# A change to a kernel

A Trainium2 kernel in Tile. Each change is traced through the code before it is run; then its result is given, and at the end why.

## The inputs

From the reference program:

~~~python
D_MODEL = 2048
BATCH = 1
SEQ = 256
DEPTH = 1
MLSTM_HEADS = 8
MLSTM_QK_DIM = 128
MLSTM_V_DIM = 256
MLSTM_QK_WIDTH = MLSTM_HEADS * MLSTM_QK_DIM
MLSTM_V_WIDTH = MLSTM_HEADS * MLSTM_V_DIM
CHUNK = 64
CONV_WIDTH = D_MODEL
CONV_GROUPS = 16
CONV_K = 3
EPS = 1e-6
SPLIT_WIDTHS = (
    MLSTM_QK_WIDTH, MLSTM_QK_WIDTH,
    MLSTM_V_WIDTH, MLSTM_V_WIDTH, MLSTM_V_WIDTH,
    MLSTM_HEADS, MLSTM_HEADS,
    CONV_WIDTH, CONV_WIDTH, CONV_WIDTH, CONV_WIDTH,
    D_MODEL, D_MODEL,
)
IN_WIDTH = sum(SPLIT_WIDTHS)
kernel_name = "hybrid_mlstm_shortconv_gated_block"
_drawn_inputs = setup_inputs
def setup_inputs(seed: int = 0) -> dict:
    key = jax.random.key(seed)
    ks = jax.random.split(key, 16)
    d = D_MODEL
    nrm = jax.random.normal
    x = nrm(ks[0], (BATCH, SEQ, d), jnp.float32)
    c = nrm(ks[1], (BATCH, d), jnp.float32)
    norm1_w = 1.0 + 0.05 * nrm(ks[2], (DEPTH, d), jnp.float32)
    w_ada = 0.3 * d ** -0.5 * nrm(ks[3], (DEPTH, d, 3 * d), jnp.float32)
    b_ada = 0.02 * nrm(ks[4], (DEPTH, 3 * d), jnp.float32)
    w_in = d ** -0.5 * nrm(ks[5], (DEPTH, d, IN_WIDTH), jnp.float32)
    b_in = 0.02 * nrm(ks[6], (DEPTH, IN_WIDTH), jnp.float32)
    offs = _split_offsets()
    f_off = offs[6]
    b_in = b_in.at[:, f_off:f_off + MLSTM_HEADS].add(jnp.linspace(3.0, 6.0, MLSTM_HEADS, dtype=jnp.float32))
    conv_w = CONV_K ** -0.5 * nrm(ks[7], (DEPTH, CONV_K, CONV_WIDTH), jnp.float32)
    headnorm_w = 1.0 + 0.05 * nrm(ks[8], (DEPTH, MLSTM_V_WIDTH), jnp.float32)
    w_proj_a = MLSTM_V_WIDTH ** -0.5 * nrm(ks[9], (DEPTH, MLSTM_V_WIDTH, d), jnp.float32)
    w_proj_b = CONV_WIDTH ** -0.5 * nrm(ks[10], (DEPTH, CONV_WIDTH, d), jnp.float32)
    w_out = d ** -0.5 * nrm(ks[11], (DEPTH, d, d), jnp.float32)
    normf_w = 1.0 + 0.05 * nrm(ks[12], (d,), jnp.float32)
    return {"x": x, "c": c, "norm1_w": norm1_w, "w_ada": w_ada, "b_ada": b_ada,
            "w_in": w_in, "b_in": b_in, "conv_w": conv_w, "headnorm_w": headnorm_w,
            "w_proj_a": w_proj_a, "w_proj_b": w_proj_b, "w_out": w_out, "normf_w": normf_w}
def setup_inputs(seed=0):
    import zlib
    import numpy as np
    out = dict(_drawn_inputs(seed))
    spreads = {}
    factors = {'norm1_w': 5.51, 'b_ada': 4.959, 'headnorm_w': 200.0}
    for name, (base, spread) in spreads.items():
        noise = np.random.default_rng([zlib.crc32(name.encode()), seed]).standard_normal(out[name].shape)
        drawn = base * np.exp(spread * noise) if base else spread * noise
        out[name] = __import__('jax').numpy.asarray(drawn.astype(out[name].dtype))
    for name, factor in factors.items():
        out[name] = (out[name] * factor).astype(out[name].dtype)
    return out
~~~

## The kernel

This version passes the check below. Parts that the changes do not touch are left out, as marked.

~~~python
from collections import deque
from contextlib import ExitStack
import concourse.bass as bass
import concourse.tile as tile
from concourse import mybir
from concourse._compat import with_exitstack
F32 = mybir.dt.float32
F32R = mybir.dt.float32r
AF = mybir.ActivationFunctionType
ALU = mybir.AluOpType
PSUM = bass.MemoryType.PSUM
S, D, NH, DK, DV = 256, 2048, 8, 128, 256
EPS = 1e-6
VW = DV + 2
OFF = {"qk": 0, "v": 2048, "o": 4096, "z": 6144, "if": 8192, "u": 8208, "B": 10256, "C": 12304,
       "zb": 14352, "gA": 16400, "gB": 18448}
COLS = ["n1", "b_shift", "b_scale", "b_gate", "qk", "gA", "gB", "u", "B", "C", "zb", "cw0", "cw1", "cw2"]
COL = {n: 16 * i for i, n in enumerate(COLS)}
NCOL = 16 * len(COLS) + 1
ROWS = ["c", "v", "o", "z", "hn", "nf"]
SEGMENTS = [("qk", 0, 1), ("v", 0, 1), ("o", 0, 2), ("z", 0, 3), ("gA", 0, 5), ("v", 1, 7), ("o", 2, 9),
            ("qk", 1, 16), ("z", 3, 16), ("o", 9, 16), ("v", 7, 16), ("gA", 5, 16)]
ADA = (2.0, 0.82, 0.45)
FEATURE = ("qk", "gA")
KEEP = 4
WARM = (9, 16)
TAIL = ((0, 512), (1024, 512), (512, 256), (1536, 256), (768, 256), (1792, 256))
def units():
    for grp, k0, k1 in SEGMENTS:
        for k in range(k0, k1):
            for half in range(2):
                yield ("outer", grp, k, half)
    for i in range(2):
        yield ("if", "if", i, 0)
    for j in range(4):
        for i in range(8):
            yield ("inner", "gB", j, i)
    for j in range(4):
        for grp in ("u", "C", "B", "zb"):
            for i in range(8):
                yield ("inner", grp, j, i)
    for j in range(4):
        for grp in ("yA", "yB"):
            for i in range(8):
                yield ("inner", grp, j, i)
    for k in range(16):
        for half in range(2):
            yield ("out", "out", k, half)
UNITS = list(units())
def alt(x):
    return x.rearrange("p (a n) -> p n a", a=2)
def unwoven(x):
    return x.rearrange("p b (n a) -> p b a n", a=2)
def halves(x):
    return x.rearrange("p b (a n) -> p b a n", a=2)
@with_exitstack
def body(ctx: ExitStack, tc: tile.TileContext, wu, wa, xT_d, x_d, cols_d, rows_d, out_d):
    nc = tc.nc
    act, dve, pool, pe, sync = nc.scalar, nc.vector, nc.gpsimd, nc.tensor, nc.sync
    slots = ctx.enter_context(tc.tile_pool(name="slots", bufs=1))
    wp = ctx.enter_context(tc.tile_pool(name="wp", bufs=1))
    ps = ctx.enter_context(tc.tile_pool(name="ps", bufs=2, space=PSUM))
    dram = ctx.enter_context(tc.tile_pool(name="dram", bufs=1, space=bass.MemoryType.DRAM))
    ctx.enter_context(tc.manual_schedule())
    RAW, AB, HL, HD = 6, 4, 3, 2
    def slot(tag, shape, name, dt=F32):
        return slots.tile(shape, dt, name=name, tag=tag)
    def psum(tag, name):
        return ps.tile([128, 2, 512], F32, name=name, tag=tag)
    def bcast_row(name, lo=0, n=D):
        return bass.AP(tensor=rows_d.tensor, offset=rows_d.offset + ROWS.index(name) * D + lo, ap=[[0, 128], [1, n]])
    cols = slot("cols", [128, NCOL], "cols")
    ident = slot("ident", [128, 128], "ident")
    ones = slot("ones", [128, 128], "ones")
    eps_c = slot("eps", [128, 1], "eps_c")
    dummy = slot("dummy", [128, 1], "dummy")
    def col(name, i, n=1):
        return cols[:, COL[name] + i:COL[name] + i + n]
    c_b = slot("cb", [128, D], "c_b")
    xT = slot("s2", [128, 16, S], "xT")
    c_row = slot("s3", [128, D], "c_row")
    dve.memset(ones, 1.0)
    dve.memset(c_row[:, 0:1024], 0.0)
    pool.memset(c_row[:, 1024:2048], 0.0)
    dve.memset(dummy, 1.0)
    dve.memset(eps_c, EPS)
    for i in range(4):
        sync.dma_start(xT[:, 4 * i:4 * i + 4, :], xT_d[:, 4 * i:4 * i + 4, :])
        if i == 0:
            sync.dma_start(c_row[0:1, :], rows_d[ROWS.index("c"):ROWS.index("c") + 1, :])
    sync.dma_start(cols, cols_d)
    pool.affine_select(ident, ones, pattern=[[-1, 128]], compare_op=ALU.is_equal, fill=0.0, base=0,
                       channel_multiplier=1)
    identr = slot("identr", [NH, NH], "identr", F32R)
    NU = len(UNITS)
    pieces = [(part, k, half) for k in range(16) for part in (1, 0) for half in range(2)]
    pieces += [(2, k, half) for k in range(16) for half in range(2)]
    stream = []
    at = [0.0] * 4
    for n in range(4, len(pieces)):
        at.append(ADA[0] if n == 4 else at[-1] + 1.0 / ADA[1 if pieces[n][0] < 2 else 2])
    nxt = 0
    for u in range(NU):
        v = max(u - HD, 0)
        need = 4 * (UNITS[v][2] + 1) if UNITS[v][0] == "outer" else 64
        while nxt < len(pieces) and (at[nxt] <= u or nxt < need):
            stream.append(("a", nxt))
            nxt += 1
        stream.append(("w", u))
    raw, head, rest, ada = {}, {}, {}, {}
    state = {"issued": 0, "done": 0, "w": 0, "a": 0, "now": 0}
    def issue():
        while state["issued"] < len(stream):
            what, n = stream[state["issued"]]
            if what == "w":
                if n >= state["w"] + RAW:
                    return
                raw[n] = wp.tile([128, 1024], F32, name=f"raw{n}", tag="raw", bufs=RAW)
                sync.dma_start(raw[n], wu[n])
            else:
                if n >= state["a"] + AB:
                    return
                ada[n] = wp.tile([128, 1024], F32, name=f"ada{n}", tag="ada", bufs=AB)
                part, k, half = pieces[n]
                sync.dma_start(ada[n], wa[part, k, half])
            state["issued"] += 1
    issue()
    act.activation(dummy, dummy, AF.Silu)
    warm = psum("a", "warm")
    def keep_warm(n):
        for _ in range(n):
            pe.matmul(warm[:, 0, 0:128], lhsT=ones, rhs=ones, start=True, stop=True)
    keep_warm(WARM[0])
    cps = []
    for i in range(2):
        cp = psum("g", f"c{i}")
        cps.append(cp)
        for b in range(2):
            lo = 1024 * i + 512 * b
            pe.matmul(cp[:, b, :], lhsT=ones, rhs=c_row[:, lo:lo + 512], start=True, stop=True)
    ssq = psum("a", "ssq")[:, 0, 0:S]
    sqs = [slot(f"s{4 + i}", [128, 4, S], f"sq{i}") for i in range(4)]
    def square(i):
        act.activation(sqs[i], xT[:, 4 * i:4 * i + 4, :], AF.Square)
    def silu_c(j):
        act.activation(c_b[:, 1024 * j:1024 * j + 1024], cps[j].rearrange("p a n -> p (a n)"), AF.Silu)
    def sum_squares(sq, first, last):
        n = sq.shape[1]
        for b in range(n):
            pe.matmul(ssq, lhsT=ones, rhs=sq[:, b, :], start=first and b == 0, stop=last and b == n - 1)
    square(0)
    square(1)
    silu_c(0)
    dve.tensor_tensor(sqs[0], sqs[0], sqs[1], op=ALU.add)
    dve.tensor_tensor(sqs[0][:, 0:2, :], sqs[0][:, 0:2, :], sqs[0][:, 2:4, :], op=ALU.add)
    sum_squares(sqs[0][:, 0:2, :], True, False)
    square(2)
    sum_squares(sqs[2], False, False)
    square(3)
    sum_squares(sqs[3], False, True)
    silu_c(1)
    act.activation(dummy, ones[:, 0:1], AF.Sqrt)
    rstd_b = wp.tile([128, S], F32, name="rstd_b", tag="drest", bufs=2)
    act.activation(rstd_b, ssq, AF.Sqrt, bias=eps_c, scale=1.0 / D)
    act.activation(identr, ident[0:NH, 0:NH], AF.Copy)
    keep_warm(WARM[1])
    bs1 = slot("bs1", [128, 16], "bs1")
    hH = slot("s0", [128, 16, S], "hH", F32R)
    hL = slot("s1", [128, 16, S], "hL", F32R)
    acc = slot("acc", [128, 3, 16, 2], "acc")
    ab = slot("ab", [128, 2, 16], "ab")
    gate = slot("gate", [128, 16], "gate")
    blocks = deque()
    def make_h(k):
        while blocks and blocks[0][1] <= k:
            k0 = blocks.popleft()[1]
            xk, b = xT[:, k0, :], ab[:, 1, k0:k0 + 1]
            act.activation(hH[:, k0, :], xk, AF.Identity, bias=b)
            dve.scalar_tensor_tensor(hL[:, k0, :], xk, b, hH[:, k0, :].bitcast(F32), op0=ALU.add, op1=ALU.subtract)
    def ada_piece(n):
        part, k, half = pieces[n]
        t = ada.pop(n)
        dve.scalar_tensor_tensor(t, t, 1.0, c_b[:, half * 1024:half * 1024 + 1024], op0=ALU.mult, op1=ALU.mult,
                                 accum_out=acc[:, part, k, half:half + 1])
        if n == 0:
            dve.tensor_scalar(bs1, cols[:, COL["b_scale"]:COL["b_scale"] + 16], 1.0, None, op0=ALU.add)
        if n == 2:
            dve.reciprocal(rstd_b, rstd_b)
        if part == 0 and half == 1:
            a, b = ab[:, 0, k:k + 1], ab[:, 1, k:k + 1]
            dve.scalar_tensor_tensor(a, acc[:, 1, k, 0:1], bs1[:, k:k + 1], acc[:, 1, k, 1:2], op0=ALU.add, op1=ALU.add)
            dve.tensor_tensor(a, a, col("n1", k), op=ALU.mult)
            dve.scalar_tensor_tensor(xT[:, k, :], xT[:, k, :], a, rstd_b, op0=ALU.mult, op1=ALU.mult)
            dve.scalar_tensor_tensor(b, acc[:, 0, k, 0:1], col("b_shift", k), acc[:, 0, k, 1:2], op0=ALU.add, op1=ALU.add)
            blocks.append((state["now"], k))
            if k == 0:
                split_head(0, 0)
                make_h(0)
                split_head(0, 1)
        if n == len(pieces) - 1:
            dve.tensor_tensor(gate, acc[:, 2, :, 0], acc[:, 2, :, 1], op=ALU.add)
            dve.tensor_tensor(gate, gate, cols[:, COL["b_gate"]:COL["b_gate"] + 16], op=ALU.add)
    keepH, keepL = {}, {}
    def split_head(n, half):
        if half == 0:
            head[n] = wp.tile([128, 1024], F32R, name=f"wh{n}", tag="wh", bufs=HL)
        act.activation(head[n][:, 512 * half:512 * half + 512], raw[n][:, 512 * half:512 * half + 512], AF.Copy)
    def split(n):
        kind, grp, k, half = UNITS[n]
        if kind == "out" and k >= 16 - KEEP:
            i = (k - (16 - KEEP)) * 2 + half
            head[n], rest[n] = keepH[i], keepL[i]
        else:
            if n:
                head[n] = wp.tile([128, 1024], F32R, name=f"wh{n}", tag="wh", bufs=HL)
            if kind != "if":
                rest[n] = wp.tile([128, 1024], F32R, name=f"wl{n}", tag="wl", bufs=HL)
        r = raw.pop(n)
        if n:
            act.activation(head[n], r, AF.Copy)
        if kind == "if":
            hv = head[n].rearrange("p (k c) -> p k c", k=8)[:, :, 64:128]
            rv = r.rearrange("p (k c) -> p k c", k=8)[:, :, 64:128]
            dve.tensor_tensor(hv, rv, hv.bitcast(F32), op=ALU.subtract)
            return
        dve.tensor_tensor(rest[n], r, head[n].bitcast(F32), op=ALU.subtract)
    def advance(upto):
        while state["done"] < len(stream):
            what, n = stream[state["done"]]
            if what == "w":
                if n > upto:
                    return
                split(n)
                state["w"] = n + 1
            else:
                ada_piece(n)
                state["a"] = n + 1
            state["done"] += 1
            issue()
    def mm_feature(tiles, w, j, sH, sL, k, first, last):
        wH, wL = w
        nb = 4 * len(tiles)
        def block(x):
            return x[k // 4][:, k % 4, :] if isinstance(x, list) else x[:, k, :]
        passes = ((wH, sH, first, False), (wH, sL, False, False), (wL, sH, False, last))
        for w, h, st, en in passes:
            for b in range(nb):
                o = tiles[b // 4].rearrange("p a (b n) -> p (a b) n", b=2)[:, b % 4, :]
                pe.matmul(o, lhsT=w[:, j + 128 * b:j + 128 * b + 128], rhs=alt(block(h)), start=st and b % 2 == 0,
                          stop=en and b % 2 == 1, skip_group_check=True)
    def stationary(a, k, t):
        return a[:, k, 128 * t:128 * t + 128] if a is hH or a is hL else a[:, k, t:S:2]
    def mm_token(o, w, c0, aH, aL, k, t, first, last, banks=(0, 1)):
        wH, wL = w
        for a, ww, st, en in ((aH, wH, first, False), (aH, wL, False, False), (aL, wH, False, last)):
            for b in banks:
                pe.matmul(o[:, b, :], lhsT=stationary(a, k, t), rhs=alt(ww[:, c0 + 512 * b:c0 + 512 * b + 512]),
                          start=st, stop=en, skip_group_check=True)
    ml = {}
    fillers = deque()
    later = deque()
    def run_fillers(n):
        for _ in range(min(n, len(fillers) + len(later))):
            (fillers or later).popleft()()
    dest = {}
    visits = {}
    def outer_begin(grp):
        if grp not in dest:
            tag = {"qk": "s3", "v": "s4", "o": "s5", "z": "s6", "gA": "s7"}[grp]
            if grp == "v":
                dest[grp] = slot(tag, [128, 2, NH, VW], "v_ext")
                dve.memset(dest[grp][:, :, :, DV:DV + 1], 1.0)
                dve.memset(dest[grp][:, :, :, DV + 1:VW], 0.0)
            elif grp in FEATURE:
                dest[grp] = slot(tag, [128, 16, S], grp)
            else:
                dest[grp] = slot(tag, [128, 2, D], grp)
        visits[grp] = visits.get(grp, 0) + 1
    def outer_evac(grp, half, tiles):
        d = dest[grp]
        for i, p in enumerate(tiles):
            if grp in FEATURE:
# ... lines 283 to 286 left out
                if visits[grp] == 1:
                    act.activation(dd, pv, AF.Copy)
                else:
                    dve.tensor_tensor(dd, pv, dd, op=ALU.add)
            else:
                if grp == "v":
                    dd = d[:, i, 4 * half:4 * half + 4, :DV]
# ... lines 294 to 297 left out
                if visits[grp] == 1:
                    act.activation(dd, pv, AF.Copy)
                else:
                    dve.tensor_tensor(dd, pv, dd, op=ALU.add)
    row_tiles = {}
    def row_load(row):
        def go():
            for half in range(2):
                bc = wp.tile([128, 1024], F32, name=f"{row}_{half}", tag="bc", bufs=2)
                sync.dma_start(bc, bcast_row(row, half * 1024, 1024))
                row_tiles[row, half] = bc
        return go
    def row_op(grp, row, op):
        d = dest[grp]
        def part(half, i):
            def go():
                bc = row_tiles[row, half]
                if grp == "v":
                    dd, bb = d[:, i, 4 * half:4 * half + 4, :DV], bc.rearrange("p (h n) -> p h n", h=4)
                else:
                    dd, bb = d[:, i, half * 1024:half * 1024 + 1024], bc
                dve.tensor_tensor(dd, dd, bb, op=op)
            return go
        return [part(half, i) for half in range(2) for i in range(2)]
    def activate(d, func):
        def part(i):
            return lambda: act.activation(d[:, i], d[:, i], func)
        return [part(i) for i in range(d.shape[1])]
    def idle():
        pass
    def outer_after(grp, last_visit):
        if not last_visit:
            return
        d = dest[grp]
        if grp in FEATURE:
            def biased(b):
                def go():
                    for i in (b, b + 1):
                        act.activation(d[:, i, :], d[:, i, :], AF.Sigmoid if grp == "gA" else AF.Identity, bias=col(grp, i))
                return go
            if grp == "qk":
                fillers.append(row_load("z"))
            (later if grp == "gA" else fillers).extend([biased(b) for b in range(0, 16, 2)])
            return
        parts = row_op(grp, grp, ALU.add)
        if grp == "v":
            vL = {}
            vH = slot("s2", [128, 2, NH, VW], "vH", F32R)
            ml["v"] = vH, vL
            def v_split(t, half):
                hs = slice(4 * half, 4 * half + 4)
                def go():
                    act.activation(vH[:, t, hs, :], d[:, t, hs, :], AF.Copy)
                    vL[t, half] = wp.tile([128, 4, VW], F32R, name=f"vL{t}{half}", tag="ada", bufs=AB)
                    dve.tensor_tensor(vL[t, half], d[:, t, hs, :], vH[:, t, hs, :].bitcast(F32), op=ALU.subtract)
                return go
            splits = [v_split(t, half) for half in range(2) for t in range(2)]
            fillers.extend(parts[:2] + [idle] + parts[2:] + [idle] + splits)
        elif grp == "o":
            for f in parts:
                fillers.extend([f, idle])
            fillers.append(row_load("v"))
            fillers.extend(activate(d.rearrange("p t (a n) -> p (t a) n", a=2), AF.Sigmoid))
        elif grp == "z":
            for f in parts:
                fillers.extend([f, idle])
            fillers.append(row_load("hn"))
            fillers.extend(activate(d.rearrange("p t (a n) -> p (t a) n", a=2), AF.Silu))
            for f in row_op("z", "hn", ALU.mult):
                fillers.extend([f, idle])
            fillers.append(row_load("o"))
    def gates_rows(pif):
        R = slot("cb", [NH, 8, S], "gate_rows")
        ml["R"] = R
        def row(i):
            def go():
                lo = 32 * i
                gh, gl = (unwoven(pif[r:r + NH, 0:1, :S]) for r in (lo, 64 + lo))
                act.activation(halves(R[:, i:i + 1, :]), gh, AF.Identity, bias=cols[lo:lo + NH, NCOL - 1:NCOL])
                act.activation(halves(R[:, 2 + i:3 + i, :]), gl, AF.Copy)
                dve.tensor_tensor(R[:, i, :], R[:, i, :], R[:, 2 + i, :], op=ALU.add)
            return go
        fillers.extendleft([row(0), row(1)])
    def gates_math():
        R = ml["R"]
        r = [R[:, i, :] for i in range(8)]
        def one():
            dve.tensor_scalar(r[2], r[1], -1.0, None, op0=ALU.mult)
            dve.tensor_tensor(r[3], r[1], r[2], op=ALU.max)
            act.activation(r[3], r[3], AF.Exp, scale=-1.0)
        def two():
            dve.tensor_scalar(r[4], r[3], 1.0, None, op0=ALU.add)
            act.activation(r[5], r[4], AF.Ln)
            dve.tensor_scalar(r[6], r[4], -1.0, None, op0=ALU.add)
            dve.tensor_tensor(r[6], r[3], r[6], op=ALU.subtract)
            dve.reciprocal(r[7], r[4])
        def three():
            dve.tensor_tensor(r[6], r[6], r[7], op=ALU.mult)
            dve.tensor_tensor(r[5], r[5], r[6], op=ALU.add)
            dve.scalar_tensor_tensor(r[1], r[1], 0.0, r[5], op0=ALU.min, op1=ALU.subtract)
            dve.memset(r[2], 0.0)
            dve.tensor_tensor_scan(r[3], r[1], r[2], 0.0, op0=ALU.add, op1=ALU.add)
        def four():
            dve.tensor_tensor(r[0], r[0], r[3], op=ALU.subtract)
            dve.tensor_tensor_scan(r[4], r[0], r[0], 0.0, op0=ALU.max, op1=ALU.max)
            dve.tensor_scalar(r[5], r[4], -1.0, None, op0=ALU.mult)
            mr = slot("mrow", [NH, 2, S], "mrow", F32R)
            ml["mr"] = mr[:, 0, :], mr[:, 1, :]
            act.activation(mr[:, 0, :], r[5], AF.Copy)
            dve.tensor_tensor(mr[:, 1, :], r[5], mr[:, 0, :].bitcast(F32), op=ALU.subtract)
            dve.scalar_tensor_tensor(r[6], r[3], -1.0, r[4], op0=ALU.mult, op1=ALU.subtract)
        return [one, two, three, four]
    def gates_cols():
        R = ml["R"]
        pt = psum("a", "gates_t")
        for t in range(2):
            ts = slice(128 * t, 128 * t + 128)
            pe.transpose(pt[:, 0, t * 8:t * 8 + 8], R[:, 0, ts], ident[0:NH, 0:NH])
            pe.transpose(pt[:, 0, 16 + t * 8:24 + t * 8], R[:, 6, ts], ident[0:NH, 0:NH])
        gc = slot("gcols", [128, 2, 2, NH], "gcols")
        ml["a"], ml["enm"] = gc[:, 0], gc[:, 1]
        act.activation(gc[:, 0].rearrange("p t h -> p (t h)"), pt[:, 0, 0:16], AF.Copy)
        act.activation(gc[:, 1].rearrange("p t h -> p (t h)"), pt[:, 0, 16:32], AF.Exp)
        ml["ss"] = slot("ss", [128, 2, NH], "ss")
    def stage_a(h):
        qk = dest["qk"]
        ml["started"] = h + 1
        p = psum("a", f"sc{h}")
        q, k = qk[:, h, :], qk[:, NH + h, :]
        pe.matmul(p[:, 0, 0:256], lhsT=k[:, 0:128], rhs=q, start=True, stop=False, skip_group_check=True)
        pe.matmul(p[:, 0, 256:384], lhsT=k[:, 128:256], rhs=q[:, 128:256], start=False, stop=True, skip_group_check=True)
        pick = identr[:, h:h + 1].to_broadcast([NH, 128])
        pe.matmul(p[:, 1, 0:256], lhsT=pick, rhs=ml["mr"][0], start=True, stop=False)
        pe.matmul(p[:, 1, 0:256], lhsT=pick, rhs=ml["mr"][1], start=False, stop=True)
        ml["p", h] = p
    def stage_b1(h):
        p = ml["p", h]
        d = wp.tile([128, 3, 128], F32, name=f"d{h}", tag="dmat", bufs=2)
        df = d.rearrange("p a n -> p (a n)")
        for lo, hi, t in ((0, 256, 0), (256, 384, 1)):
            dve.tensor_scalar(df[:, lo:hi], p[:, 1, 128 * t:256], ml["a"][:, t, h:h + 1], 0.0, op0=ALU.add, op1=ALU.min)
        act.activation(df, df, AF.Exp)
        pool.affine_select(d[:, 0:3:2, :], d[:, 0:3:2, :], pattern=[[0, 2], [1, 128]], compare_op=ALU.is_ge,
                           fill=0.0, base=0, channel_multiplier=-1)
        ml["d", h] = d
    def stage_b2(h):
        p = ml.pop(("p", h))
        df = ml["d", h].rearrange("p a n -> p (a n)")
        dve.scalar_tensor_tensor(df, p[:, 0, 0:384], DK ** -0.5, df, op0=ALU.mult, op1=ALU.mult)
        dH = wp.tile([128, 3, 128], F32R, name=f"dh{h}", tag="dhead", bufs=2)
        dL = wp.tile([128, 3, 128], F32R, name=f"dl{h}", tag="drest", bufs=2)
        act.activation(dH, ml["d", h], AF.Copy)
        ml["d", h] = dH, dL, ml["d", h]
    def stage_b3(h):
        dH, dL, d = ml["d", h]
        dve.tensor_tensor(dL, d, dH.bitcast(F32), op=ALU.subtract)
        ml["d", h] = dH, dL
    def stage_c(h):
        dH, dL = ml.pop(("d", h))
        vH, vL = ml["v"]
        p = psum("a", f"num{h}")
        for t in range(2):
            terms = []
            for s in range(t + 1):
                vh, vl = vH[:, s, h, :], vL[s, h // 4][:, h % 4, :]
                terms += [(dH[:, t + s, :], vh), (dH[:, t + s, :], vl), (dL[:, t + s, :], vh)]
            for i, (d, v) in enumerate(terms):
                pe.matmul(p[:, t, :VW], lhsT=d, rhs=v, start=(i == 0), stop=(i == len(terms) - 1))
        ml["n", h] = p
    def stage_d(h):
        p = ml.pop(("n", h))
        o = dest["o"]
        dn = wp.tile([128, 2, 1], F32, name=f"dn{h}", tag="dn", bufs=2)
        den = p[:, :, DV:DV + 1]
        dve.scalar_tensor_tensor(dn, den, -1.0, ml["enm"][:, :, h:h + 1], op0=ALU.mult, op1=ALU.max)
        dve.tensor_tensor(dn, den, dn, op=ALU.max)
        dve.reciprocal(dn, dn)
        for t in range(2):
            ov = o[:, t, h * DV:h * DV + DV]
            dve.scalar_tensor_tensor(ov, p[:, t, :DV], dn[:, t, :], ov, op0=ALU.mult, op1=ALU.mult)
    def stage_s(h):
        o = dest["o"]
        junk = wp.tile([128, 2, DV], F32, name=f"sq_{h}", tag="bc", bufs=2)
        for t in range(2):
            act.activation(junk[:, t, :], o[:, t, h * DV:h * DV + DV], AF.Square, accum_out=ml["ss"][:, t, h:h + 1])
    def stage_e():
        ss = ml["ss"]
        act.activation(ss, ss, AF.Sqrt, bias=eps_c, scale=1.0 / DV)
        dve.reciprocal(ss, ss)
    def stage_y(h):
        o, z, ss = dest["o"], dest["z"], ml["ss"]
        for t in range(2):
            c = slice(h * DV, h * DV + DV)
            dve.scalar_tensor_tensor(o[:, t, c], o[:, t, c], ss[:, t, h:h + 1], z[:, t, c], op0=ALU.mult, op1=ALU.mult)
    def stage_t(i):
        o = dest["o"]
        if i == 0:
            ml["haH"] = slot("s3", [128, 16, S], "haH", F32R)
            ml["haL"] = []
        p = psum("a", f"yt{i}")
        pv = p.rearrange("p a (b n) -> p (a b) n", b=2)
        for b in range(4):
            for t in range(2):
                kb = 4 * i + b
                pe.transpose(pv[:, b, 128 * t:128 * t + 128], o[:, t, 128 * kb:128 * kb + 128], ident)
        hh, ll = ml["haH"][:, 4 * i:4 * i + 4, :], wp.tile([128, 4, S], F32R, name=f"haL{i}", tag="ada", bufs=AB)
        ml["haL"].append(ll)
        act.activation(hh, pv, AF.Copy)
        dve.tensor_tensor(ll, pv, hh.bitcast(F32), op=ALU.subtract)
        if i == 3:
            ml["x"] = slot("s5", [128, 2, D], "x_res")
            sync.dma_start(ml["x"], x_d.rearrange("(t p) d -> p t d", p=128))
    def queue_mlstm():
        def heads(*calls):
            live = [(f, h) for f, h in calls if 0 <= h < NH]
            def go():
                for f, h in live:
                    f(h)
            return go
        fillers.extend(gates_math())
        fillers.extend([idle, idle, gates_cols])
        for i in range(NH + 3):
            fillers.append(heads((stage_s, i - 4), (stage_b1, i - 1)))
            fillers.append(heads((stage_b2, i - 1), (stage_d, i - 3), (stage_b3, i - 1)))
            fillers.append(heads((stage_c, i - 2), (stage_a, i)))
        fillers.append(lambda: (stage_s(NH - 1), stage_e()))
        def y2(i):
            return lambda: (stage_y(i), stage_y(i + 1))
        def yt(i):
            return lambda: stage_t(i)
        fillers.extend([y2(0), y2(2), yt(0), y2(4), yt(1), y2(6), yt(2), idle, yt(3)])
    hb = {}
    def operands(grp):
        if grp == "yA":
            return ml["haH"], ml["haL"]
        if grp == "yB":
            return hb["H"], hb["L"]
        return hH, hL
    def inner_evac(grp, j, p):
        pv = p.rearrange("p a (b n) -> p (a b) n", b=2)
        blocks = [4 * j + b for b in range(4)]
        js = slice(4 * j, 4 * j + 4)
        if grp == "gB":
            if j == 0:
                hb["g"] = slot("s4", [128, 16, S], "gB")
            g = hb["g"][:, js, :]
            for b in range(4):
                act.activation(g[:, b, :], pv[:, b, :], AF.Identity, bias=col("gB", blocks[b]))
        elif grp == "u":
            if j == 0:
                hb["cv"] = slot("cb", [128, 2, 4, S], "conv_tmp")
            u = hb["cv"][:, 0]
            for b in range(4):
                act.activation(u[:, b, :], pv[:, b, :], AF.Identity, bias=col("u", blocks[b]))
        elif grp == "C":
            cu = wp.tile([128, 4, S + 4], F32, name=f"cu{j}", tag="bc", bufs=2)
            u, y = hb["cv"][:, 0], hb["cv"][:, 1]
            pool.memset(cu[:, :, 0:4:2], 0.0)
            for b in range(4):
                dve.scalar_tensor_tensor(cu[:, b, 4:], pv[:, b, :], col("C", blocks[b]), u[:, b, :],
                                         op0=ALU.add, op1=ALU.mult)
            dve.tensor_copy(cu[:, :, 1:4:2], cu[:, :, S:S + 4:2])
            def conv(b):
                def go():
                    dve.tensor_scalar(y[:, b, :], cu[:, b, 0:S], col("cw0", blocks[b]), None, op0=ALU.mult)
                    dve.scalar_tensor_tensor(y[:, b, :], cu[:, b, 2:S + 2], col("cw1", blocks[b]), y[:, b, :],
                                             op0=ALU.mult, op1=ALU.add)
                    dve.scalar_tensor_tensor(y[:, b, :], cu[:, b, 4:S + 4], col("cw2", blocks[b]), y[:, b, :],
                                             op0=ALU.mult, op1=ALU.add)
                return go
# ... lines 568 to 580 left out
            def one():
                dve.tensor_tensor(y, y, sz, op=ALU.mult)
            def two():
                h, l = halves(hb["H"][:, js, :]), halves(hb["L"][:, js, :])
                act.activation(h, unwoven(y), AF.Copy)
                dve.tensor_tensor(l, unwoven(y), h.bitcast(F32), op=ALU.subtract)
# ... lines 587 to 597 left out
            def merge():
                dve.tensor_tensor(g, g, a, op=ALU.add)
            def merge_split():
                act.activation(hb["mH"][:, js, :], g, AF.Copy)
                dve.tensor_tensor(hb["mL"][:, js, :], g, hb["mH"][:, js, :].bitcast(F32), op=ALU.subtract)
            fillers.extend([merge, merge_split])
    fin = {}
    def out_prepare():
        for i, tag in enumerate(("s2", "s6")):
            t = slot(tag, [128, 4, 1024], f"keepH{i}", F32R)
            for b in range(4):
                keepH[4 * i + b] = t[:, b, :]
        for i, tag in enumerate(("s3", "s4")):
            t = slot(tag, [128, 4, 1024], f"keepL{i}", F32R)
            for b in range(4):
                keepL[4 * i + b] = t[:, b, :]
    def gate_broadcast():
        row = dram.tile([16, 128], F32, name="gate_row")
        sync.dma_start(row.rearrange("k p -> p k"), gate)
        fin["gate_b"] = slot("cb", [128, D], "gate_b")
        sync.dma_start(fin["gate_b"], bass.AP(tensor=row.tensor, offset=row.offset, ap=[[0, 128], [1, D]]))
    def norm_weights():
        for i in range(2):
            fin["nf", i] = wp.tile([128, 1024], F32, name=f"nf{i}", tag="ada", bufs=AB)
            sync.dma_start(fin["nf", i], bcast_row("nf", 1024 * i, 1024))
# ... lines 623 to 628 left out
        cs = slice(lo, lo + n)
# ... lines 630 to 637 left out
        act.activation(x, r, AF.Square, accum_out=ss)
        if not t or lo < 1536:
            pool.tensor_tensor(r, r, norm_row(lo, n), op=ALU.mult)
    def norm_row(lo, n):
        return fin["nf", lo // 1024][:, lo % 1024:lo % 1024 + n]
    def out_partial(step):
        ss, sl = fin["ss"][:, 1, :], fin["ssl"]
        if step == 0:
            dve.tensor_scalar(ss[:, 1:2], ss[:, 0:1], ss[:, 2:3], sl[:, 0:1], op0=ALU.add, op1=ALU.add)
        else:
            dve.tensor_scalar(ss[:, 1:2], ss[:, 1:2], sl[:, 1:2], sl[:, 2:3], op0=ALU.add, op1=ALU.add)
            dve.tensor_scalar(ss[:, 3:4], ss[:, 1:2], 1.0 / D, EPS, op0=ALU.mult, op1=ALU.add)
    def out_root(t):
        tot = fin["tot"][:, t, :]
        if t == 0:
            dve.tensor_reduce(tot, fin["ss"][:, t, :], axis=mybir.AxisListType.X, op=ALU.add)
            act.activation(tot, tot, AF.Sqrt, bias=eps_c, scale=1.0 / D)
        else:
            act.activation(tot, fin["ssl"][:, 3:4], AF.Sqrt, bias=fin["ss"][:, t, 3:4], scale=1.0 / D)
# ... lines 657 to 674 left out
    for n, (kind, grp, k, half) in enumerate(UNITS):
# ... lines 676 to 739 left out
        else:
# ... lines 741 to 746 left out
            if kept:
                if k == 15:
                    for b in range(2):
                        out_evac(0, 1024 * half + 512 * b, 512, cur[0, half][:, b, :])
            else:
                mm_token(cur[1, half], w, 0, hb["mH"], hb["mL"], k, 1, k == 0, False)
                head.pop(n)
                rest.pop(n)
            run_fillers(len(fillers) if kept else 1)
    for lo, n in TAIL:
        half, c0 = divmod(lo, 1024)
        b, at_b = divmod(c0, 512)
        p = cur[1, half][:, b, at_b:at_b + n]
        for k in range(16 - KEEP, 16):
            u = NU - 2 * (16 - k) + half
            for a, w in ((hb["mH"], head[u]), (hb["mH"], rest[u]), (hb["mL"], head[u])):
                wb = alt(w[:, 512 * b:512 * b + 512])[:, at_b // 2:(at_b + n) // 2, :]
                pe.matmul(p, lhsT=stationary(a, k, 1), rhs=wb, start=False,
                          stop=k == 15 and w is head[u] and a is hb["mL"], skip_group_check=True)
        out_evac(1, lo, n, p)
        if (lo, n) == TAIL[0]:
            out_root(0)
        elif (lo, n) in TAIL[2:4]:
            out_finish(0, (0, 1) if (lo, n) == TAIL[2] else (2, 3))
        if (lo, n) in (TAIL[3], TAIL[5]):
            out_partial(TAIL.index((lo, n)) - 3)
    out_root(1)
    out_finish(1, (0, 2, 1, 3))
def kernel(**inputs):
    import numpy as np
    import concourse.bacc as _bacc
    import concourse.tile as _tile
    from concourse.bass_utils import run_bass_kernel_spmd as _run
    a = {k: np.asarray(v) for k, v in inputs.items()}
    w_in, wpa, wpb, w_out = a["w_in"][0], a["w_proj_a"][0], a["w_proj_b"][0], a["w_out"][0]
    b_in = a["b_in"][0]
    w_if = np.zeros((D, 128), w_in.dtype)
    for lo in (0, 64):
        w_if[:, lo:lo + NH] = w_in[:, OFF["if"]:OFF["if"] + NH]
        w_if[:, lo + 32:lo + 32 + NH] = w_in[:, OFF["if"] + NH:OFF["if"] + 2 * NH]
    def evens_odds(blk):
        return blk.reshape(128, 2, 256, 2).transpose(0, 1, 3, 2).reshape(128, 1024)
    def unit(kind, grp, k, half):
        if kind == "outer":
            c = OFF[grp] + 1024 * half
            blk = w_in[128 * k:128 * k + 128, c:c + 1024]
            return blk if grp in FEATURE else evens_odds(blk)
        if kind == "out":
            return evens_odds(w_out[128 * k:128 * k + 128, 1024 * half:1024 * half + 1024])
        if kind == "if":
            return w_if[1024 * k:1024 * k + 1024].reshape(8, 128, 128).transpose(1, 0, 2).reshape(128, 1024)
        src, c = {"yA": (wpa, 0), "yB": (wpb, 0)}.get(grp, (w_in, OFF.get(grp)))
        blk = src[256 * half:256 * half + 256, c + 512 * k:c + 512 * k + 512]
        return blk.reshape(2, 128, 512).transpose(1, 0, 2).reshape(128, 1024)
    wu = np.stack([unit(*u) for u in UNITS])
    wa = np.ascontiguousarray(a["w_ada"][0].T).reshape(3, 16, 128, 2, 1024).transpose(0, 1, 3, 2, 4)
    x = a["x"][0]
    xT = np.ascontiguousarray(x.T).reshape(16, 128, S).transpose(1, 0, 2)
    def c16(v):
        return v.reshape(-1, 128).T
    b_ada = a["b_ada"][0]
    parts = {"n1": a["norm1_w"][0], "b_shift": b_ada[0:D], "b_scale": b_ada[D:2 * D], "b_gate": b_ada[2 * D:],
             "cw0": a["conv_w"][0, 0], "cw1": a["conv_w"][0, 1], "cw2": a["conv_w"][0, 2]}
    bif = np.zeros((128, 1), b_in.dtype)
    bif[0:NH, 0] = b_in[OFF["if"]:OFF["if"] + NH]
    bif[32:32 + NH, 0] = b_in[OFF["if"] + NH:OFF["if"] + 2 * NH]
    cols = np.concatenate([c16(parts[n] if n in parts else b_in[OFF[n]:OFF[n] + D]) for n in COLS] + [bif], axis=1)
    rows = np.stack([a["c"][0], b_in[OFF["v"]:OFF["v"] + D], b_in[OFF["o"]:OFF["o"] + D],
                     b_in[OFF["z"]:OFF["z"] + D], a["headnorm_w"][0], a["normf_w"]])
    arrays = {"wu": wu, "wa": wa, "xT": xT, "x": x, "cols": cols, "rows": rows}
    arrays = {k: np.ascontiguousarray(v) for k, v in arrays.items()}
    nc = _bacc.Bacc("TRN2", target_bir_lowering=False, num_devices=1, dynamic_dma_scratch_size=1024)
    aps = [nc.dram_tensor(k, v.shape, mybir.dt.from_np(v.dtype), kind="ExternalInput").ap() for k, v in arrays.items()]
    aps.append(nc.dram_tensor("out", (S, D), F32, kind="ExternalOutput").ap())
    with _tile.TileContext(nc) as tc:
        body(tc, *aps)
    r = _run(nc, [arrays], core_ids=[0])
    return r.results[0]["out"].reshape(1, S, D)
~~~

## The check

Each version is built for the chip and then run in the instruction-level simulator with its race detector on. The run must end, and the outputs must be finite and agree with the reference within bounds. A version can fail by a data race, a semaphore race, a deadlock, NaN or inf, wrong values, a read of memory that it has not written, or a refusal by the build. The simulator fills memory that was never written with NaN and refuses most reads of bytes that still belong to an earlier tile. Tile gives a tile its slot at its first write; tiles of one tag take their slots in the order in which the code first writes them, while other ready work may be reordered; a deadlock over slots is found when the kernel is built.

## Change 1, to the kernel above

~~~diff
--- before.py
+++ after.py
@@ -20,10 +20,11 @@
 ROWS = ["c", "v", "o", "z", "hn", "nf"]
 SEGMENTS = [("qk", 0, 1), ("v", 0, 1), ("o", 0, 2), ("z", 0, 3), ("gA", 0, 5), ("v", 1, 7), ("o", 2, 9),
             ("qk", 1, 16), ("z", 3, 16), ("o", 9, 16), ("v", 7, 16), ("gA", 5, 16)]
-ADA = (2.0, 0.82, 0.45)
+ADA = (2.0, 0.41)
+GATE = (168.0, 0.2)
 FEATURE = ("qk", "gA")
 KEEP = 4
-WARM = (9, 16)
+WARM = (9, 5, 8, 12)
 TAIL = ((0, 512), (1024, 512), (512, 256), (1536, 256), (768, 256), (1792, 256))
 def units():
     for grp, k0, k1 in SEGMENTS:
@@ -62,7 +63,7 @@
     ps = ctx.enter_context(tc.tile_pool(name="ps", bufs=2, space=PSUM))
     dram = ctx.enter_context(tc.tile_pool(name="dram", bufs=1, space=bass.MemoryType.DRAM))
     ctx.enter_context(tc.manual_schedule())
-    RAW, AB, HL, HD = 6, 4, 3, 2
+    RAW, AB, HL, HD = 6, 2, 3, 2
     def slot(tag, shape, name, dt=F32):
         return slots.tile(shape, dt, name=name, tag=tag)
     def psum(tag, name):
@@ -86,43 +87,52 @@
     dve.memset(eps_c, EPS)
     for i in range(4):
         sync.dma_start(xT[:, 4 * i:4 * i + 4, :], xT_d[:, 4 * i:4 * i + 4, :])
-        if i == 0:
-            sync.dma_start(c_row[0:1, :], rows_d[ROWS.index("c"):ROWS.index("c") + 1, :])
+    act.dma_start(c_row[0:1, :], rows_d[ROWS.index("c"):ROWS.index("c") + 1, :])
     sync.dma_start(cols, cols_d)
     pool.affine_select(ident, ones, pattern=[[-1, 128]], compare_op=ALU.is_equal, fill=0.0, base=0,
                        channel_multiplier=1)
     identr = slot("identr", [NH, NH], "identr", F32R)
     NU = len(UNITS)
-    pieces = [(part, k, half) for k in range(16) for part in (1, 0) for half in range(2)]
-    pieces += [(2, k, half) for k in range(16) for half in range(2)]
+    items = [(part, 0, half) for part in (1, 0) for half in range(2)]
+    items += [(part, k, None) for k in range(1, 16) for part in (1, 0)]
+    NA = len(items)
+    items += [(2, k, half) for k in range(16) for half in range(2)]
+    at = [0.0] * 4 + [ADA[0] + n / ADA[1] for n in range(30)] + [GATE[0] + n / GATE[1] for n in range(32)]
     stream = []
-    at = [0.0] * 4
-    for n in range(4, len(pieces)):
-        at.append(ADA[0] if n == 4 else at[-1] + 1.0 / ADA[1 if pieces[n][0] < 2 else 2])
     nxt = 0
     for u in range(NU):
         v = max(u - HD, 0)
-        need = 4 * (UNITS[v][2] + 1) if UNITS[v][0] == "outer" else 64
-        while nxt < len(pieces) and (at[nxt] <= u or nxt < need):
-            stream.append(("a", nxt))
+        need = 4 + 2 * UNITS[v][2] if UNITS[v][0] == "outer" else NA
+        while nxt < len(items) and (at[nxt] <= u or nxt < need):
+            stream.append(("a" if nxt < NA else "r", nxt))
             nxt += 1
         stream.append(("w", u))
     raw, head, rest, ada = {}, {}, {}, {}
-    state = {"issued": 0, "done": 0, "w": 0, "a": 0, "now": 0}
+    state = {"issued": 0, "done": 0, "taken": [0, 0], "freed": [0, 0], "now": 0}
+    def ring(what, n):
+        return (0, True) if what != "a" else (1, items[n][2] != 0)
     def issue():
         while state["issued"] < len(stream):
             what, n = stream[state["issued"]]
+            q, last = ring(what, n)
+            if state["taken"][q] >= state["freed"][q] + (RAW, AB)[q]:
+                return
             if what == "w":
-                if n >= state["w"] + RAW:
-                    return
                 raw[n] = wp.tile([128, 1024], F32, name=f"raw{n}", tag="raw", bufs=RAW)
                 sync.dma_start(raw[n], wu[n])
+            elif what == "r":
+                part, k, half = items[n]
+                ada[n] = wp.tile([128, 1024], F32, name=f"ada{n}", tag="raw", bufs=RAW)
+                sync.dma_start(ada[n], wa[part, k, :, 1024 * half:1024 * half + 1024])
             else:
-                if n >= state["a"] + AB:
-                    return
-                ada[n] = wp.tile([128, 1024], F32, name=f"ada{n}", tag="ada", bufs=AB)
-                part, k, half = pieces[n]
-                sync.dma_start(ada[n], wa[part, k, half])
+                part, k, half = items[n]
+                if half != 1:
+                    ada[n] = wp.tile([128, D], F32, name=f"ada{n}", tag="ada", bufs=AB)
+                else:
+                    ada[n] = ada[n - 1]
+                cs = slice(0, D) if half is None else slice(1024 * half, 1024 * half + 1024)
+                sync.dma_start(ada[n][:, cs], wa[part, k, :, cs])
+            state["taken"][q] += last
             state["issued"] += 1
     issue()
     act.activation(dummy, dummy, AF.Silu)
@@ -138,32 +148,46 @@
         for b in range(2):
             lo = 1024 * i + 512 * b
             pe.matmul(cp[:, b, :], lhsT=ones, rhs=c_row[:, lo:lo + 512], start=True, stop=True)
-    ssq = psum("a", "ssq")[:, 0, 0:S]
+    ssq = psum("a", "ssq")
     sqs = [slot(f"s{4 + i}", [128, 4, S], f"sq{i}") for i in range(4)]
     def square(i):
         act.activation(sqs[i], xT[:, 4 * i:4 * i + 4, :], AF.Square)
     def silu_c(j):
         act.activation(c_b[:, 1024 * j:1024 * j + 1024], cps[j].rearrange("p a n -> p (a n)"), AF.Silu)
-    def sum_squares(sq, first, last):
-        n = sq.shape[1]
-        for b in range(n):
-            pe.matmul(ssq, lhsT=ones, rhs=sq[:, b, :], start=first and b == 0, stop=last and b == n - 1)
+    def fold(i):
+        sq = sqs[i][:, 0:2, :]
+        dve.tensor_tensor(sq, sq, sqs[i][:, 2:4, :], op=ALU.add)
+        for b in range(2):
+            for t in range(2):
+                pe.matmul(ssq[:, t, 0:128], lhsT=sq[:, b, 128 * t:128 * t + 128], rhs=ones,
+                          start=i == 0 and b == 0, stop=i == 3 and b == 1)
     square(0)
     square(1)
     silu_c(0)
+    keep_warm(WARM[1])
     dve.tensor_tensor(sqs[0], sqs[0], sqs[1], op=ALU.add)
-    dve.tensor_tensor(sqs[0][:, 0:2, :], sqs[0][:, 0:2, :], sqs[0][:, 2:4, :], op=ALU.add)
-    sum_squares(sqs[0][:, 0:2, :], True, False)
+    fold(0)
     square(2)
-    sum_squares(sqs[2], False, False)
+    fold(2)
     square(3)
-    sum_squares(sqs[3], False, True)
+    fold(3)
     silu_c(1)
     act.activation(dummy, ones[:, 0:1], AF.Sqrt)
+    rs = slot("rs", [128, 2, 1], "rs")
+    act.activation(rs, ssq[:, :, 0:1], AF.Sqrt, bias=eps_c, scale=1.0 / D)
+    act.activation(identr, ident[0:NH, 0:NH], AF.Copy)
+    keep_warm(WARM[2])
     rstd_b = wp.tile([128, S], F32, name="rstd_b", tag="drest", bufs=2)
-    act.activation(rstd_b, ssq, AF.Sqrt, bias=eps_c, scale=1.0 / D)
-    act.activation(identr, ident[0:NH, 0:NH], AF.Copy)
-    keep_warm(WARM[1])
+    rb = psum("g", "rb")
+    def x_norm():
+        dve.reciprocal(rs, rs)
+        for t in range(2):
+            dg = wp.tile([128, 128], F32, name=f"dg{t}", tag="dmat", bufs=2)
+            act.activation(dg, ident, AF.Copy, scale=rs[:, t, :])
+            pe.matmul(rb[:, 0, 128 * t:128 * t + 128], lhsT=ones, rhs=dg, start=(t == 0), stop=(t == 1),
+                      skip_group_check=True)
+        keep_warm(WARM[3])
+        act.activation(rstd_b, rb[:, 0, 0:S], AF.Copy)
     bs1 = slot("bs1", [128, 16], "bs1")
     hH = slot("s0", [128, 16, S], "hH", F32R)
     hL = slot("s1", [128, 16, S], "hL", F32R)
@@ -178,26 +202,33 @@
             act.activation(hH[:, k0, :], xk, AF.Identity, bias=b)
             dve.scalar_tensor_tensor(hL[:, k0, :], xk, b, hH[:, k0, :].bitcast(F32), op0=ALU.add, op1=ALU.subtract)
     def ada_piece(n):
-        part, k, half = pieces[n]
-        t = ada.pop(n)
-        dve.scalar_tensor_tensor(t, t, 1.0, c_b[:, half * 1024:half * 1024 + 1024], op0=ALU.mult, op1=ALU.mult,
-                                 accum_out=acc[:, part, k, half:half + 1])
+        part, k, half = items[n]
+        t, cb = ada.pop(n), c_b
+        if half is not None:
+            cs = slice(1024 * half, 1024 * half + 1024)
+            t, cb = t[:, cs] if n < NA else t, c_b[:, cs]
+        i = half or 0
+        dve.scalar_tensor_tensor(t, t, 1.0, cb, op0=ALU.mult, op1=ALU.mult, accum_out=acc[:, part, k, i:i + 1])
+        a, b = ab[:, 0, k:k + 1], ab[:, 1, k:k + 1]
+        xk = xT[:, k, :]
         if n == 0:
             dve.tensor_scalar(bs1, cols[:, COL["b_scale"]:COL["b_scale"] + 16], 1.0, None, op0=ALU.add)
-        if n == 2:
-            dve.reciprocal(rstd_b, rstd_b)
-        if part == 0 and half == 1:
-            a, b = ab[:, 0, k:k + 1], ab[:, 1, k:k + 1]
-            dve.scalar_tensor_tensor(a, acc[:, 1, k, 0:1], bs1[:, k:k + 1], acc[:, 1, k, 1:2], op0=ALU.add, op1=ALU.add)
-            dve.tensor_tensor(a, a, col("n1", k), op=ALU.mult)
-            dve.scalar_tensor_tensor(xT[:, k, :], xT[:, k, :], a, rstd_b, op0=ALU.mult, op1=ALU.mult)
-            dve.scalar_tensor_tensor(b, acc[:, 0, k, 0:1], col("b_shift", k), acc[:, 0, k, 1:2], op0=ALU.add, op1=ALU.add)
+        elif n == 1:
+            x_norm()
+            dve.tensor_tensor(acc[:, 1, 0, 0:1], acc[:, 1, 0, 0:1], acc[:, 1, 0, 1:2], op=ALU.add)
+        elif n == 3:
+            dve.tensor_tensor(acc[:, 0, 0, 0:1], acc[:, 0, 0, 0:1], acc[:, 0, 0, 1:2], op=ALU.add)
+        if n == 2 or part == 1 and k > 0:
+            dve.tensor_scalar(a, acc[:, 1, k, 0:1], bs1[:, k:k + 1], col("n1", k), op0=ALU.add, op1=ALU.mult)
+            dve.scalar_tensor_tensor(xk, xk, a, rstd_b if k else rb[:, 0, 0:S], op0=ALU.mult, op1=ALU.mult)
+        if n == 3 or part == 0 and k > 0:
+            dve.tensor_tensor(b, acc[:, 0, k, 0:1], col("b_shift", k), op=ALU.add)
             blocks.append((state["now"], k))
             if k == 0:
                 split_head(0, 0)
                 make_h(0)
                 split_head(0, 1)
-        if n == len(pieces) - 1:
+        if n == len(items) - 1:
             dve.tensor_tensor(gate, acc[:, 2, :, 0], acc[:, 2, :, 1], op=ALU.add)
             dve.tensor_tensor(gate, gate, cols[:, COL["b_gate"]:COL["b_gate"] + 16], op=ALU.add)
     keepH, keepL = {}, {}
@@ -231,10 +262,10 @@
                 if n > upto:
                     return
                 split(n)
-                state["w"] = n + 1
             else:
                 ada_piece(n)
-                state["a"] = n + 1
+            q, last = ring(what, n)
+            state["freed"][q] += last
             state["done"] += 1
             issue()
     def mm_feature(tiles, w, j, sH, sL, k, first, last):
@@ -348,7 +379,9 @@
                 hs = slice(4 * half, 4 * half + 4)
                 def go():
                     act.activation(vH[:, t, hs, :], d[:, t, hs, :], AF.Copy)
-                    vL[t, half] = wp.tile([128, 4, VW], F32R, name=f"vL{t}{half}", tag="ada", bufs=AB)
+                    if t == 0:
+                        both = wp.tile([128, 2, 4, VW], F32R, name=f"vL{half}", tag="ada", bufs=AB)
+                        vL[0, half], vL[1, half] = both[:, 0], both[:, 1]
                     dve.tensor_tensor(vL[t, half], d[:, t, hs, :], vH[:, t, hs, :].bitcast(F32), op=ALU.subtract)
                 return go
             splits = [v_split(t, half) for half in range(2) for t in range(2)]
@@ -500,8 +533,10 @@
             for t in range(2):
                 kb = 4 * i + b
                 pe.transpose(pv[:, b, 128 * t:128 * t + 128], o[:, t, 128 * kb:128 * kb + 128], ident)
-        hh, ll = ml["haH"][:, 4 * i:4 * i + 4, :], wp.tile([128, 4, S], F32R, name=f"haL{i}", tag="ada", bufs=AB)
-        ml["haL"].append(ll)
+        if i % 2 == 0:
+            both = wp.tile([128, 8, S], F32R, name=f"haL{i}", tag="ada", bufs=AB)
+            ml["haL"] += [both[:, 0:4, :], both[:, 4:8, :]]
+        hh, ll = ml["haH"][:, 4 * i:4 * i + 4, :], ml["haL"][i]
         act.activation(hh, pv, AF.Copy)
         dve.tensor_tensor(ll, pv, hh.bitcast(F32), op=ALU.subtract)
         if i == 3:
@@ -799,7 +834,7 @@
         blk = src[256 * half:256 * half + 256, c + 512 * k:c + 512 * k + 512]
         return blk.reshape(2, 128, 512).transpose(1, 0, 2).reshape(128, 1024)
     wu = np.stack([unit(*u) for u in UNITS])
-    wa = np.ascontiguousarray(a["w_ada"][0].T).reshape(3, 16, 128, 2, 1024).transpose(0, 1, 3, 2, 4)
+    wa = np.ascontiguousarray(a["w_ada"][0].T).reshape(3, 16, 128, D)
     x = a["x"][0]
     xT = np.ascontiguousarray(x.T).reshape(16, 128, S).transpose(1, 0, 2)
     def c16(v):
~~~

### Trace

1. Hunks in order.
   - Constants: `ADA` loses its third entry, `GATE = (168.0, 0.2)` is new, and `WARM` has four counts.
   - `AB` goes from 4 to 2 (tag "ada").
   - The `c_row` DMA moves from sync to act.
   - `pieces` becomes `items`: 4 halves, 30 full rows, 32 gate halves. `at`, `need`, `ring` and `issue` are rewritten, and gate items ("r") use tag "raw".
   - `ssq` takes both banks of a tag "a" tile. `fold`, `rs`, `x_norm` and `rb` (tag "g") are new, and `dg` uses tag "dmat".
   - `ada_piece` does full-row reductions, and `advance` counts `freed` per ring.
   - `vL` pairs and `haL` pairs share double-size "ada" tiles.
   - The host layout of `wa` becomes (3, 16, 128, D).

2. Item counts. `items` holds 4 + 30 + 32 = 66 entries, and `at` holds 4 + 30 + 32 = 66. `NA` is 34. Block k ≥ 1 has its scale item at index 2k+2 and its shift item at 2k+3. `need = 4 + 2 * UNITS[v][2]` covers index 2k+3, so block k is complete before unit v with that k is reached at u = v + 2. At k = 15, need is 34. The pacing also reaches item 33 at 2 + 29/0.41 = 72.7. The counts agree.

3. Ring of "ada", first trips. a0 has half 0, so `last` is False. Taken is 0, and a tile is allocated. a1 shares that tile and taken becomes 1. a2 allocates the second tile, and a3 makes taken 2. w0 and w1 go on ring 0. a4 then meets 2 >= 0 + 2 and returns. After item 1, `freed[1]` is 1 and a4 may be issued into the first tile's slot, whose last reader is item 1. A middle trip, n = 20, has half None, and `None != 0` is True, so one is taken and one freed. At item 33 the ring drains. This ring closes.

4. Ring 0 mixes "w" and "r" in stream order. Allocation, `taken` and `freed` all follow that same order, and both kinds use tag "raw" with 6 buffers of 4096 bytes. `split` pops raw, and `ada_piece` pops ada. No slot is overrun in this ring.

5. Sizes for "ada". The `vL` pair is 2·4·258·4 = 8256 bytes, and two make 16512. Before, four tiles of 4128 bytes made 16512. The added space is `rs`, 8 bytes before padding, so no total needs forming. `v_split` comes after the last v visit, which ends at unit 2·69 = 138, while the "ada" items end near 73. For each half, t = 0 is queued before t = 1, so `both` exists before `vL[1, half]` is used. `haL` at i = 0 and 2 appends two views each, and `ml["haL"][i]` exists at every i.

6. The norm path. `fold` writes bank t of `ssq` from `sq[:, b, 128t:128t+128]` against `ones`, with `start` at i = 0, b = 0 for each bank and `stop` at i = 3, b = 1. Each bank holds one group, so the Trainium skill's PSUM rule that `first_mm` clears the written bank on the written quadrants does no harm. i = 1 was added into `sqs[0]` beforehand. `rs` is the square root per token, and its reciprocal is taken in `x_norm`. `dg` is the identity scaled per partition, and `ones.T @ dg` places the value of token 128t+j in column j on all partitions. In `rb` the second matmul has `start=False` in columns 128:256, whose bits the first cleared, so it overwrites. `rstd_b` is written before item 4 reads it, and block 0 reads `rb` itself: one PSUM input, legal for VectorE.

7. The third "g" tile, `rb`, needs `cps[0]`, whose reader `silu_c(0)` is earlier in the code. `warm` and `ssq` hold the two "a" slots, and both finish in the startup part. The `c_row` row DMA on act writes bytes that the two memsets wrote, a dependency that Tile tracks. No fault arises here.

8. The reduction arithmetic. For k ≥ 1 the full-row sum goes to `acc[:, part, k, 0:1]`. For k = 0 two halves are added at n = 1 and n = 3. The gate uses `i = half`, so both `acc[:, 2, :, 0]` and `[..., 1]` are written. The host slice `wa[part, k, :, cs]` matches (3, 16, 128, D).

9. The gate items were moved in time; who still reads what? `at` gives item 34 the time 168, item 35 the time 173, and item 65 the time 168 + 31·5 = 323. `need` is only 34 beyond the outer units, so nothing pulls the gate items earlier. Outer units number 2·(69 + 11) = 160, the "if" units are 160 and 161, gB is 162 to 193, and u at j = 0 is 194 to 201. In the stream item 34 thus stands before w168 and item 65 before w323. Each executes `dve.scalar_tensor_tensor(t, t, 1.0, cb, ...)` with `cb` a slice of `c_b`.

10. Is `c_b` still held then? It is `slot("cb", [128, D], "c_b")` in the pool "slots" with `bufs=1`. The same tag is taken by `R = slot("cb", [NH, 8, S], "gate_rows")`, written by `row(i)` after the "if" product, and by `hb["cv"] = slot("cb", [128, 2, 4, S], "conv_tmp")` in `inner_evac` for u, j = 0, near unit 201. No hunk renames either. Under the old pacing the last gate item came at 2 + 60/0.82 + 31/0.45, about 144, before unit 160, so `c_b` was dead in time. Now all 32 gate reads come after unit 160.

11. Could hidden lines run the gate items early? `advance(upto)` stops at the first "w" above `upto`, and `split` of a unit needs buffers in tags "raw", "wh" and "wl". The latter two have 3 buffers, released only by that unit's matmuls, so the lookahead is a few units. Item 65 before w323 cannot be reached before the evacuation near unit 201. Whatever the hidden call sites are, `conv_tmp` is written long before item 65 in the code, and the y2 and stage work on `gate_rows` lies in between.

12. Consequence. `gate_rows` gets its slot at its first write, which needs `c_b` released, and a release waits for all accessors of the tile, item 65's read included. That read is on the Vector queue behind the `gates_math` and conv instructions on `gate_rows` and `conv_tmp`. Its operand also arrives in "raw" buffers that free only as the matmuls go on. So the first write of `gate_rows` waits for item 65, and item 65 waits for work behind that first write. The schedule is manual, so no reordering lifts the late reads. The cycle exists on every schedule.

13. Does it appear instead as a stale read? That would need the slot to be handed over while `c_b` still has readers, and the release rule forbids it. The cycle is met first, when slots are allotted at build.

14. Remaining place: `norm_weights` takes two "ada" slots after the `haL` pairs. Its call site is left out, so no verdict rests on it.

15. Weighing: the rings, sizes, PSUM groups and arithmetic close. The single-buffer "cb" slot, still needed by gate items up to unit 323 while `gate_rows` and `conv_tmp` claim it from about unit 162, is certain. The forecast is a slot deadlock found when the kernel is built.

Verdict before the run: it deadlocks (chance of passing: 4 in 100).

### Result

The version deadlocked.

~~~text
DeadlockException: Deadlock detected!
Tile gate_rows_4251 (needed by I-4252, InstActivation from kernel.py::409) is waiting for a slot of tag 'cb' of pool 'slots' (bufs=1); all of that tag's slots are held by c_b_73.
Tile raw169_4259 (needed by I-4260, InstDMACopy from kernel.py::122) is waiting for a slot of tag 'raw' of pool 'wp' (bufs=6); all of that tag's slots are held by ada34_4208, raw164_4084, raw165_4114, raw166_4143, raw167_4174, raw168_4233.
If the tiles on a line above must be live at the same time, raise bufs= for their tag or give some of them another tag.
  line 856, in kernel: with _tile.TileContext(nc) as tc:
~~~

## Trying a fix

Steps 9, 10 and 12 found it: gate_rows_4251 wants the only 'cb' slot, which c_b_73 holds for the gate items. ada34_4208 sits among the six 'raw' holders, so raw169_4259 waits too. GATE's start of 168 sets it off; the last item must precede unit 160.

~~~diff
--- before.py
+++ after.py
@@ -22,5 +22,5 @@
             ("qk", 1, 16), ("z", 3, 16), ("o", 9, 16), ("v", 7, 16), ("gA", 5, 16)]
 ADA = (2.0, 0.41)
-GATE = (168.0, 0.2)
+GATE = (74.0, 0.4)
 FEATURE = ("qk", "gA")
 KEEP = 4
~~~

Item 34 now stands before w74, after item 33, and item 65 at 74 + 31/0.4 = 151.5, before w152. All reads of c_b then precede gate_rows in the code, so 'cb' is released in time. Ring 0 still counts both kinds in stream order, and no space is added. The remaining risk is a second fault hidden by the first, such as the two 'ada' tiles of norm_weights, whose call is left out. Chance of passing: 87 in 100.

The patched version passed the check.

The run confirms that ending the gate reads before `gate_rows` is written cures the slot cycle; the patched version was not run on a chip. It gives up the late spread, from w168 to w323, and keeps the separate rate and the "raw" ring. The cause's "must precede unit 160" is too strict: item 65 must precede the first write of `gate_rows`, after "if" units 160 and 161. No hunk of change 1 was tested alone.

## Why change 1 failed

The rule, one slot released after all accessors of its tile, is Tile's, and tag "cb" of pool "slots" has `bufs=1`. In the passing kernel the last piece came at 2 + 59/0.82 + 32/0.45, about 145. The last read of `c_b` therefore stood before unit 160 in the stream, ahead of the first write of `gate_rows`. That pacing alone protected the shared slot.

On a chip. The build stops while the instructions are being ordered, so no program exists and nothing reaches a chip.

The trace in hindsight. The forecast of a deadlock at build was right, and steps 9, 10 and 12 decided it.

Step 10 is false in one count: "2 + 60/0.82 + 31/0.45, about 144". There are 59 steps at 0.82, for n = 5 to 63, and 32 at 0.45, for n = 64 to 95, giving about 145. The conclusion, before unit 160, stands.

Recounted and right: 160 outer units, 66 items, 34 in `NA`, 16512 bytes for "ada". Step 11 is false where it names "the y2 and stage work on `gate_rows`": in the printed code only `row`, `gates_math` and `gates_cols` touch that tile, while the stages use `mrow`, `gcols`, `ss` and others.

Steps 11 and 14 touched left-out call sites; the verdict did not need the details of those. The patched version differs from the failing one in the `GATE` line alone, so its pass bears out steps 3, 4, 6 and 7 on the rings and the norm path as far as the check sees them.

To carry over. When a change moves work later in a paced stream, find each tile that this work still reads and compare its last read with the first write of the next tile that takes the same slot. With one buffer, that is the next tile of the tag.
